# First projection of the HGRN mixer: loads, hi/lo splits and matmuls interleaved by half

A Trainium2 kernel in raw Bass, reviewed for correctness before it was run.

## The reference

~~~python
import jax
import jax.numpy as jnp
from jax import lax
import numpy as np
D_MODEL = 1024
BATCH = 1
SEQ = 256
DEPTH = 2
DEC_BATCH = 8
DEC_SEQ = 1
PAST_LEN = 2048
PAGE_SIZE = 128
N_EVEN = (DEPTH + 1) // 2
N_ODD = DEPTH // 2
ALPHA = (2 * DEPTH) ** 0.25
BETA = (8 * DEPTH) ** -0.25
LN_EPS = 1e-5
MIX_WIDTH = D_MODEL
A_HEADS = 4
A_DK = 128
A_DV = 128
A_WIDTH = A_HEADS * A_DV
A_CHUNK = 64
B_WIDTH = MIX_WIDTH - A_WIDTH
POOL_SIZES = (2, 4, 8, 16)
B_GROUPS = len(POOL_SIZES)
B_GW = B_WIDTH // B_GROUPS
POOL_CTX = max(POOL_SIZES) - 1
IN_A_WIDTH = 2 * A_HEADS * A_DK + 2 * A_WIDTH + B_WIDTH
C_HEADS = 16
C_KV_HEADS = 2
C_GROUP = C_HEADS // C_KV_HEADS
C_HD = 64
WINDOW = 128
C_SCALE = C_HD ** -0.5
IN_C_WIDTH = (C_HEADS + 2 * C_KV_HEADS) * C_HD
N_MEM = 256
M_HEADS = 4
M_HD = D_MODEL // M_HEADS
M_SCALE = M_HD ** -0.5
PEER_HEADS = 8
N_KEYS = 128
N_EXPERTS = N_KEYS * N_KEYS
PEER_DQ = 256
PEER_TOPK = 16
PEER_BLOCK = 128
kernel_name = 'hybrid_hgrn2_pool_swa_peer_step'
F32 = jnp.float32
def layer_norm(x, g, b):
    xf = x.astype(F32)
    mu = jnp.mean(xf, -1, keepdims=True)
    var = jnp.mean(jnp.square(xf - mu), -1, keepdims=True)
    return ((xf - mu) * lax.rsqrt(var + LN_EPS) * g.astype(F32) + b.astype(F32)).astype(x.dtype)
def post_norm(x, h, g, b):
    return layer_norm(ALPHA * x + h.astype(x.dtype), g, b)
def gla_chunked(q, k, v, log_f, s0):
    B, T, H, _ = q.shape
    DV = v.shape[-1]
    c = min(A_CHUNK, T)
    n = -(-T // c)
    tp = n * c
    def prep(a):
        a = jnp.pad(a.astype(F32), ((0, 0), (0, tp - T), (0, 0), (0, 0)))
        return jnp.moveaxis(a.reshape(B, n, c, H, a.shape[-1]), 1, 0)
    causal = jnp.tril(jnp.ones((c, c), bool))[None, :, :, None, None]
    def step(s, inp):
        qc, kc, vc, gc = inp
        b = jnp.cumsum(gc, axis=1)
        o_inter = jnp.einsum('bthk,bhkv->bthv', qc * jnp.exp(b), s)
        diff = b[:, :, None] - b[:, None, :]
        decay = jnp.where(causal, jnp.exp(jnp.minimum(diff, 0.0)), 0.0)
        att = jnp.einsum('bthk,bshk,btshk->bths', qc, kc, decay)
        o_intra = jnp.einsum('bths,bshv->bthv', att, vc)
        bl = b[:, -1]
        s_new = jnp.exp(bl)[..., None] * s + jnp.einsum('bshk,bshv->bhkv', kc * jnp.exp(bl[:, None] - b), vc)
        return s_new, o_inter + o_intra
    s_fin, o = lax.scan(step, s0.astype(F32), (prep(q), prep(k), prep(v), prep(log_f)))
    o = jnp.moveaxis(o, 0, 1).reshape(B, tp, H, DV)[:, :T]
    return o, s_fin
def pool_mixer(u, ctx, pos0, pool_w, pool_scale):
    B, T, W = u.shape
    ue = jnp.concatenate([ctx.astype(u.dtype), u], axis=1)
    cs = jnp.cumsum(ue.astype(F32), axis=1)
    cs = jnp.concatenate([jnp.zeros((B, 1, W), F32), cs], axis=1)
    pos = pos0 + jnp.arange(T)
    outs = []
    for gi, w in enumerate(POOL_SIZES):
        sl = slice(gi * B_GW, (gi + 1) * B_GW)
        hi = cs[:, POOL_CTX + 1:POOL_CTX + 1 + T, sl]
        lo = cs[:, POOL_CTX + 1 - w:POOL_CTX + 1 - w + T, sl]
        cnt = jnp.minimum(pos + 1, w).astype(F32)[None, :, None]
        outs.append((hi - lo) / cnt - u[:, :, sl].astype(F32))
    pooled = jnp.stack(outs, axis=2)
    y = jnp.einsum('btgc,gcd->btgd', pooled, pool_w.astype(F32)).reshape(B, T, W) * pool_scale.astype(F32)
    return y.astype(u.dtype), ue[:, -POOL_CTX:]
def hgrn_pool_mixer(x, a_idx, w_in, gamma, norm_g, pool_w, pool_scale, w_out, s0, pool_ctx, pos0):
    B, T, _ = x.shape
    proj = jnp.einsum('btd,de->bte', x, w_in)
    qk_w = A_HEADS * A_DK
    q, f, i, g, u = jnp.split(proj, [qk_w, 2 * qk_w, 2 * qk_w + A_WIDTH, 2 * qk_w + 2 * A_WIDTH], axis=-1)
    lb = jnp.cumsum(jax.nn.softmax(gamma.astype(F32), axis=0), axis=0)[a_idx]
    fg = lb + (1.0 - lb) * jax.nn.sigmoid(f.astype(F32))
    heads = lambda a, d: a.reshape(B, T, A_HEADS, d)
    o, s_new = gla_chunked(heads(jax.nn.silu(q.astype(F32)), A_DK), heads(1.0 - fg, A_DK),
                           heads(i, A_DV), heads(jnp.log(fg), A_DK), s0)
    o = o * lax.rsqrt(jnp.mean(jnp.square(o), -1, keepdims=True) + LN_EPS)
    o = (o.reshape(B, T, A_WIDTH) * norm_g.astype(F32) * jax.nn.silu(g.astype(F32))).astype(x.dtype)
    pooled, ctx_new = pool_mixer(u, pool_ctx, pos0, pool_w, pool_scale)
    out = jnp.einsum('bte,ed->btd', jnp.concatenate([o, pooled], axis=-1), w_out)
    return out, s_new.astype(s0.dtype), ctx_new
def sink_softmax(s, mask, sink):
    s = jnp.where(mask, s, -jnp.inf)
    m = jnp.maximum(jnp.max(s, -1, keepdims=True), sink)
    p = jnp.exp(s - m)
    return p / (jnp.sum(p, -1, keepdims=True) + jnp.exp(sink - m))
def swa_banded(q, k, v, sink):
    B, T = q.shape[:2]
    nb = -(-T // WINDOW)
    tp = nb * WINDOW
    padt = lambda a: jnp.pad(a, ((0, 0), (0, tp - T)) + ((0, 0),) * (a.ndim - 2))
    qb = padt(q).reshape(B, nb, WINDOW, C_KV_HEADS, C_GROUP, C_HD)
    kb = padt(k).reshape(B, nb, WINDOW, C_KV_HEADS, C_HD)
    vb = padt(v).reshape(B, nb, WINDOW, C_KV_HEADS, C_HD)
    prev = lambda a: jnp.pad(a, ((0, 0), (1, 0), (0, 0), (0, 0), (0, 0)))[:, :-1]
    kk = jnp.concatenate([prev(kb), kb], axis=2)
    vv = jnp.concatenate([prev(vb), vb], axis=2)
    s = jnp.einsum('bnqhgd,bnkhd->bnhgqk', qb, kk).astype(F32) * C_SCALE
    qi = jnp.arange(WINDOW)[:, None]
    kj = jnp.arange(2 * WINDOW)[None, :]
    band = (kj > qi) & (kj <= qi + WINDOW)
    first = (jnp.arange(nb)[:, None, None] > 0) | (kj >= WINDOW)[None]
    mask = (band[None] & first)[None, :, None, None]
    p = sink_softmax(s, mask, sink[None, None, :, :, None, None])
    o = jnp.einsum('bnhgqk,bnkhd->bnqhgd', p.astype(vv.dtype), vv)
    return o.reshape(B, tp, C_KV_HEADS, C_GROUP, C_HD)[:, :T]
def swa_with_buffer(q, kk, vv, sink):
    T = q.shape[1]
    s = jnp.einsum('bqhgd,bkhd->bhgqk', q, kk).astype(F32) * C_SCALE
    qi = jnp.arange(T)[:, None]
    kj = jnp.arange(WINDOW + T)[None, :]
    mask = ((kj > qi) & (kj <= qi + WINDOW))[None, None, None]
    p = sink_softmax(s, mask, sink[None, :, :, None, None])
    return jnp.einsum('bhgqk,bkhd->bqhgd', p.astype(vv.dtype), vv)
def swa_mixer(x, w_in, sinks, w_out, cache_k=None, cache_v=None):
    B, T, _ = x.shape
    proj = jnp.einsum('btd,de->bte', x, w_in)
    q, k, v = jnp.split(proj, [C_HEADS * C_HD, (C_HEADS + C_KV_HEADS) * C_HD], axis=-1)
    q = q.reshape(B, T, C_KV_HEADS, C_GROUP, C_HD)
    k = k.reshape(B, T, C_KV_HEADS, C_HD)
    v = v.reshape(B, T, C_KV_HEADS, C_HD)
    sink = sinks.astype(F32).reshape(C_KV_HEADS, C_GROUP)
    if cache_k is None:
        o = swa_banded(q, k, v, sink)
        new_k, new_v = k[:, -WINDOW:], v[:, -WINDOW:]
    else:
        kk = jnp.concatenate([cache_k.astype(k.dtype), k], axis=1)
        vv = jnp.concatenate([cache_v.astype(v.dtype), v], axis=1)
        o = swa_with_buffer(q, kk, vv, sink)
        new_k, new_v = kk[:, -WINDOW:], vv[:, -WINDOW:]
    out = jnp.einsum('bte,ed->btd', o.reshape(B, T, C_HEADS * C_HD), w_out)
    return out, new_k, new_v
def mem_kv(mem, w_kv):
    B, M, _ = mem.shape
    k, v = jnp.split(jnp.einsum('bmd,de->bme', mem, w_kv), 2, axis=-1)
    return k.reshape(B, M, M_HEADS, M_HD), v.reshape(B, M, M_HEADS, M_HD)
def cross_attn(x, mk, mv, w_q, w_o):
    B, T, _ = x.shape
    q = jnp.einsum('btd,de->bte', x, w_q).reshape(B, T, M_HEADS, M_HD)
    s = jnp.einsum('bthd,bmhd->bhtm', q, mk.astype(q.dtype)).astype(F32) * M_SCALE
    p = jax.nn.softmax(s, axis=-1)
    o = jnp.einsum('bhtm,bmhd->bthd', p.astype(q.dtype), mv.astype(q.dtype))
    return jnp.einsum('bte,ed->btd', o.reshape(B, T, M_HEADS * M_HD), w_o)
def peer_ffn(x, w_q, subkeys, u_tab, v_tab):
    B, T, D = x.shape
    xt = x.reshape(B * T, D)
    n = xt.shape[0]
    nb = -(-n // PEER_BLOCK)
    xt = jnp.pad(xt, ((0, nb * PEER_BLOCK - n), (0, 0))).reshape(nb, PEER_BLOCK, D)
    def one_block(xb):
        q = jnp.einsum('td,de->te', xb, w_q).reshape(PEER_BLOCK, PEER_HEADS, 2, PEER_DQ // 2)
        s = jnp.einsum('thpc,hpkc->thpk', q, subkeys).astype(F32)
        v1, i1 = lax.top_k(s[:, :, 0], PEER_TOPK)
        v2, i2 = lax.top_k(s[:, :, 1], PEER_TOPK)
        cand = (v1[..., :, None] + v2[..., None, :]).reshape(PEER_BLOCK, PEER_HEADS, PEER_TOPK * PEER_TOPK)
        cidx = (i1[..., :, None] * N_KEYS + i2[..., None, :]).reshape(PEER_BLOCK, PEER_HEADS, PEER_TOPK * PEER_TOPK)
        top_s, sel = lax.top_k(cand, PEER_TOPK)
        eidx = jnp.take_along_axis(cidx, sel, axis=-1).reshape(PEER_BLOCK, PEER_HEADS * PEER_TOPK)
        gates = jax.nn.softmax(top_s, axis=-1).reshape(PEER_BLOCK, PEER_HEADS * PEER_TOPK)
        h = jax.nn.gelu(jnp.einsum('td,ted->te', xb, u_tab[eidx]).astype(F32))
        w = (gates * h).astype(xb.dtype)
        return jnp.einsum('te,ted->td', w, v_tab[eidx])
    y = lax.map(one_block, xt).reshape(nb * PEER_BLOCK, D)[:n]
    return y.reshape(B, T, D)
def setup_inputs(seed: int = 0) -> dict:
    key = jax.random.key(seed)
    ks = jax.random.split(key, 40)
    nrm = lambda k, shape, scale: jax.random.normal(k, shape, F32) * scale
    d = D_MODEL
    w_in_c = jnp.concatenate([
        nrm(ks[13], (N_ODD, d, (C_HEADS + C_KV_HEADS) * C_HD), d ** -0.5),
        nrm(ks[14], (N_ODD, d, C_KV_HEADS * C_HD), d ** -0.5 * BETA)], axis=-1)
    mem_wkv = jnp.concatenate([
        nrm(ks[18], (DEPTH, d, M_HEADS * M_HD), d ** -0.5),
        nrm(ks[19], (DEPTH, d, M_HEADS * M_HD), d ** -0.5 * BETA)], axis=-1)
    return {
        'x_prompt': nrm(ks[0], (BATCH, SEQ, d), 1.0),
        'x_sample': nrm(ks[1], (DEC_BATCH, DEC_SEQ, d), 1.0),
        'mem_prompt': nrm(ks[2], (BATCH, N_MEM, d), 1.0),
        'state_hgrn': nrm(ks[3], (N_EVEN, DEC_BATCH, A_HEADS, A_DK, A_DV), 0.5),
        'state_pool': nrm(ks[4], (N_EVEN, DEC_BATCH, POOL_CTX, B_WIDTH), 1.0),
        'cache_swa_k': nrm(ks[5], (N_ODD, DEC_BATCH, WINDOW, C_KV_HEADS, C_HD), 1.0),
        'cache_swa_v': nrm(ks[6], (N_ODD, DEC_BATCH, WINDOW, C_KV_HEADS, C_HD), 1.0),
        'cache_mem_k': nrm(ks[7], (DEPTH, DEC_BATCH, N_MEM, M_HEADS, M_HD), 1.0),
        'cache_mem_v': nrm(ks[8], (DEPTH, DEC_BATCH, N_MEM, M_HEADS, M_HD), 0.5),
        'w_in_a': nrm(ks[9], (N_EVEN, d, IN_A_WIDTH), d ** -0.5),
        'hgrn_gamma': nrm(ks[10], (N_EVEN + 1, A_HEADS * A_DK), 0.5),
        'hgrn_norm_g': 1.0 + nrm(ks[11], (N_EVEN, A_WIDTH), 0.05),
        'pool_w': nrm(ks[12], (N_EVEN, B_GROUPS, B_GW, B_GW), B_GW ** -0.5),
        'pool_scale': 1.0 + nrm(ks[20], (N_EVEN, B_WIDTH), 0.05),
        'w_out_a': nrm(ks[21], (N_EVEN, MIX_WIDTH, d), MIX_WIDTH ** -0.5 * BETA),
        'w_in_c': w_in_c,
        'attn_sinks': nrm(ks[15], (N_ODD, C_HEADS), 1.0),
        'w_out_c': nrm(ks[16], (N_ODD, C_HEADS * C_HD, d), (C_HEADS * C_HD) ** -0.5 * BETA),
        'mem_wq': nrm(ks[17], (DEPTH, d, M_HEADS * M_HD), d ** -0.5),
        'mem_wkv': mem_wkv,
        'mem_wo': nrm(ks[22], (DEPTH, M_HEADS * M_HD, d), (M_HEADS * M_HD) ** -0.5 * BETA),
        'peer_wq': nrm(ks[23], (DEPTH, d, PEER_HEADS * PEER_DQ), d ** -0.5),
        'peer_subkeys': nrm(ks[24], (DEPTH, PEER_HEADS, 2, N_KEYS, PEER_DQ // 2), (PEER_DQ // 2) ** -0.5),
        'peer_u': nrm(ks[25], (DEPTH, N_EXPERTS, d), d ** -0.5),
        'peer_v': nrm(ks[26], (DEPTH, N_EXPERTS, d), BETA),
        'ln_g': 1.0 + nrm(ks[27], (DEPTH, 3, d), 0.05),
        'ln_b': nrm(ks[28], (DEPTH, 3, d), 0.02),
    }
def reference(x_prompt, x_sample, mem_prompt, state_hgrn, state_pool, cache_swa_k, cache_swa_v,
              cache_mem_k, cache_mem_v, w_in_a, hgrn_gamma, hgrn_norm_g, pool_w, pool_scale, w_out_a,
              w_in_c, attn_sinks, w_out_c, mem_wq, mem_wkv, mem_wo, peer_wq, peer_subkeys, peer_u,
              peer_v, ln_g, ln_b):
    yp, ys = x_prompt, x_sample
    bp = x_prompt.shape[0]
    hgrn_p, hgrn_s, pool_p, pool_s = [], [], [], []
    swa_kp, swa_ks, swa_vp, swa_vs = [], [], [], []
    mem_kp, mem_vp = [], []
    for l in range(DEPTH):
        if l % 2 == 0:
            a = l // 2
            s0 = jnp.zeros((bp, A_HEADS, A_DK, A_DV), yp.dtype)
            ctx0 = jnp.zeros((bp, POOL_CTX, B_WIDTH), yp.dtype)
            hp, sp_new, cp_new = hgrn_pool_mixer(yp, a, w_in_a[a], hgrn_gamma, hgrn_norm_g[a], pool_w[a],
                                                 pool_scale[a], w_out_a[a], s0, ctx0, 0)
            hs, ss_new, cs_new = hgrn_pool_mixer(ys, a, w_in_a[a], hgrn_gamma, hgrn_norm_g[a], pool_w[a],
                                                 pool_scale[a], w_out_a[a], state_hgrn[a], state_pool[a], PAST_LEN)
            hgrn_p.append(sp_new)
            hgrn_s.append(ss_new)
            pool_p.append(cp_new)
            pool_s.append(cs_new)
        else:
            c = l // 2
            hp, kp_new, vp_new = swa_mixer(yp, w_in_c[c], attn_sinks[c], w_out_c[c])
            hs, ks_new, vs_new = swa_mixer(ys, w_in_c[c], attn_sinks[c], w_out_c[c], cache_swa_k[c], cache_swa_v[c])
            swa_kp.append(kp_new)
            swa_ks.append(ks_new)
            swa_vp.append(vp_new)
            swa_vs.append(vs_new)
        yp = post_norm(yp, hp, ln_g[l, 0], ln_b[l, 0])
        ys = post_norm(ys, hs, ln_g[l, 0], ln_b[l, 0])
        mk, mv = mem_kv(mem_prompt, mem_wkv[l])
        mem_kp.append(mk)
        mem_vp.append(mv)
        yp = post_norm(yp, cross_attn(yp, mk, mv, mem_wq[l], mem_wo[l]), ln_g[l, 1], ln_b[l, 1])
        ys = post_norm(ys, cross_attn(ys, cache_mem_k[l], cache_mem_v[l], mem_wq[l], mem_wo[l]), ln_g[l, 1], ln_b[l, 1])
        yp = post_norm(yp, peer_ffn(yp, peer_wq[l], peer_subkeys[l], peer_u[l], peer_v[l]), ln_g[l, 2], ln_b[l, 2])
        ys = post_norm(ys, peer_ffn(ys, peer_wq[l], peer_subkeys[l], peer_u[l], peer_v[l]), ln_g[l, 2], ln_b[l, 2])
    return (yp, ys, jnp.stack(hgrn_p), jnp.stack(hgrn_s), jnp.stack(pool_p), jnp.stack(pool_s),
            jnp.stack(swa_kp), jnp.stack(swa_ks), jnp.stack(swa_vp), jnp.stack(swa_vs),
            jnp.stack(mem_kp), jnp.stack(mem_vp))
_drawn_inputs = setup_inputs
def setup_inputs(seed=0):
    import zlib
    import numpy as np
    out = dict(_drawn_inputs(seed))
    spreads = {}
    factors = {'attn_sinks': 8.0}
    for name, (base, spread) in spreads.items():
        noise = np.random.default_rng([zlib.crc32(name.encode()), seed]).standard_normal(out[name].shape)
        drawn = base * np.exp(spread * noise) if base else spread * noise
        out[name] = jnp.asarray(drawn.astype(out[name].dtype))
    for name, factor in factors.items():
        out[name] = (out[name] * factor).astype(out[name].dtype)
    return out
~~~

## The kernel before

This version passed the check below.

Parts that the change does not touch are left out, as marked.

~~~python
from contextlib import ExitStack
import concourse.bass as bass
from concourse import mybir
F32 = mybir.dt.float32
F32R = mybir.dt.float32r
F16 = mybir.dt.float16
U32 = mybir.dt.uint32
ALU = mybir.AluOpType
ACT = mybir.ActivationFunctionType
AX = mybir.AxisListType.X
P = 128
D = 1024
DC = D // P
TP = 256
TS = 8
T = TP + TS
TX = T + 2
LAYERS = 2
ALPHA = float((2 * LAYERS) ** 0.25)
EPS = 1e-5
HEADS_A = 4
BLK = 16
CHUNK = 64
LEVELS = tuple(1 << i for i in range(6))
POOL_SIZES = (2, 4, 8, 16)
CTX = 15
KV = 2
HEADS_C = 16
HD = 64
MH = 4
MHD = 256
NMEM = 256
PH = 8
TOPK = 16
NKEYS = 128
LOWEST = -3.0e38
SLOTS = 4
HC = DC // 2
KEYS_LATER = 3
C_ID, C_ONE, C_MEAN, C_HEAD, C_IOTA = (n * P for n in range(5))
C_MASK = 5 * P
C_EPS = C_MASK + 3 * P
C_BLK = C_EPS + 1
C_END = C_BLK + P // BLK
# ... lines 45 to 61 left out
class Step:
    def __init__(self, nc, io, top):
        self.nc, self.io = nc, io
        self.sb = lambda name, shape, dt=F32, ctx=top: ctx.enter_context(nc.sbuf_tensor(name, shape, dt))
# ... lines 66 to 78 left out
        self.ps = top.enter_context(nc.psum_tensor("banks", [P, 8, 512], F32))
        self.slab_ready = [nc.alloc_semaphore(f"slab_ready{s}") for s in range(SLOTS)]
        self.product_done = nc.alloc_semaphore("projection_product_done")
        self.slab_hi_ready = nc.alloc_semaphore("projection_slab_hi_ready")
        self.slab_lo_ready = [nc.alloc_semaphore(f"projection_slab_lo{g}_ready") for g in range(2)]
        self.half_product_done = nc.alloc_semaphore("projection_half_product_done")
        self.split_number = {}
        self.mixed_split = (None, None)
        self.u_split = nc.alloc_semaphore("u_half_slab_split")
        self.u_product = nc.alloc_semaphore("u_half_product_done")
        self.v_split = nc.alloc_semaphore("v_half_slab_split")
        self.stored = nc.alloc_semaphore("outputs_stored")
        self.constants_ready = nc.alloc_semaphore("constants_ready")
        self.vector_done = nc.alloc_semaphore("vector_instruction_done")
        self.scalar_done = nc.alloc_semaphore("scalar_instruction_done")
        self.gpsimd_done = nc.alloc_semaphore("gpsimd_instruction_done")
# ... lines 95 to 97 left out
        self.hidden = nc.dram_tensor("decoded_hidden", (P, NKEYS * TS), F32, kind="Internal").ap()
# ... lines 99 to 126 left out
    def sem(self, name):
        s = self.nc.alloc_semaphore(name)
# ... lines 129 to 139 left out
    def slot_free(self, sp, n):
# ... lines 141 to 143 left out
        if kind == "projection":
            sp.wait_ge(self.product_done, k + 1)
        else:
            sp.wait_ge(self.u_product if kind == "u" else self.v_split, 2 * (k + 1))
    def load_until(self, sp, end):
        for n in range(self.loaded, min(end, len(self.slabs))):
            _, _, src, k = self.slabs[n]
# ... lines 151 to 182 left out
def number_slabs(step, first, count):
    for n in range(first, first + count):
        step.split_number.setdefault(n, len(step.split_number))
def split_high(step, act, n):
    nc, k = step.nc, step.split_number[n]
    step.wait_slab(act, n)
    for g in range(2):
        if n - 2 in step.split_number:
            if g == 0:
                act.wait_ge(step.half_product_done, step.split_number[n - 2] + 1)
            else:
                act.wait_ge(step.product_done, step.product_count(n - 2))
        cs = slice(g * HC, (g + 1) * HC)
        nc.scalar.activation(step.slab_hi[:, (k + 1) % 2, cs], step.slab(n)[:, cs], ACT.Copy).then_inc(step.slab_hi_ready, 1)
def split_low(step, engine, n, halves):
    nc, k = step.nc, step.split_number[n]
    for g in halves:
        cs = slice(g * HC, (g + 1) * HC)
        engine.wait_ge(step.slab_hi_ready, 2 * k + g + 1)
        (nc.gpsimd if engine is nc.gpsimd else nc.vector).tensor_tensor(
            step.ring_lo[:, n % SLOTS, cs], step.slab(n)[:, cs], step.slab_hi[:, (k + 1) % 2, cs].bitcast(F32),
            ALU.subtract).then_inc(step.slab_lo_ready[g], 1)
def slabs_split(step, pool, n, halves=(0,)):
    for g in halves:
        pool.wait_ge(step.slab_lo_ready[g], step.split_number[n] + 1)
def product(step, pe, n, bank, s_part=None, operand=None, width=T, between=None, s_from=0, s_ahead=None):
    nc, k = step.nc, step.split_number[n]
# ... lines 210 to 212 left out
    for c in range(DC):
        if c % HC == 0:
            pe.wait_ge(step.slab_lo_ready[c // HC], k + 1)
        if s_part is not None and c >= s_from:
            pe.wait_ge(s_part, c + 1 - s_from)
# ... lines 218 to 222 left out
        if c == HC - 1:
            last.then_inc(step.half_product_done, 1)
        if between is not None and c == between[0]:
            between[1]()
    last.then_inc(step.product_done, 1)
QUERY_BANKS = 6
MEAN_BANK, VAR_BANK = 6, 7
class Fold:
    def __init__(self, step, layer, which, count, room, split=0, chunks=0, operand=None, first_bank=3, mixed=(None, None)):
        self.operand, self.first_bank = operand or step.operand, first_bank
        self.mixed_written, self.ahead_split = mixed
# ... lines 234 to 267 left out
    def tensor(self, pe, late=None):
# ... lines 269 to 271 left out
        def mean_product():
            pe.wait_ge(self.added, DC - 2)
            nc.tensor.matmul(mean, step.mean_d, self.total, start=True, stop=False)
            pe.wait_ge(self.res, DC)
            nc.tensor.matmul(mean, step.mean_d, step.x[:, DC - 1, :], start=False, stop=True).then_inc(self.mean, 1)
        for j in range(DC):
            if j >= 3:
# ... lines 279 to 294 left out
    def scalar(self, act, result, scale, after, before_last=None):
# ... lines 296 to 315 left out
        def columns(k):
            act.wait_ge(step.product_done, step.product_count(self.query + k))
            nc.scalar.activation(self.columns[:, k, :], step.ps[:, self.bank(k), T:TX], ACT.Copy,
                                 scale=scale).then_inc(self.cols, 1)
# ... lines 320 to 351 left out
    def vector(self, dve, result, scale, after, ready=None):
        step, nc = self.step, self.step.nc
        hi, lo = step.operand
        for c in range(self.chunks, DC):
            dve.wait_ge(self.mixed_hi, c + 1 - self.chunks)
            nc.vector.tensor_tensor(lo[:, c, :], step.mixed[:, c, :], hi[:, c, :].bitcast(F32),
                                    ALU.subtract).then_inc(self.mixed_lo, 1)
            if c == self.chunks + HC - 1 and not self.split:
                split_low(step, dve, self.base, (1,))
        dve.wait_ge(self.mixed_hi, DC + 1 - self.chunks)
        nc.vector.tensor_tensor(step.later[:, 1, :, T:TX], step.ln[:, self.sub].rearrange("p w c -> p c w"),
                                step.later[:, 0, :, T:TX].bitcast(F32), ALU.subtract)
# ... lines 364 to 371 left out
        for j in range(DC):
            if j:
                scaled(j - 1)
            if j < DC - 1:
                split_low(step, dve, self.base + j + 2, (1,))
            dve.wait_ge(step.product_done, step.product_count(self.base + j))
            nc.vector.scalar_tensor_tensor(out=step.x[:, j, :], in0=step.x[:, j, :], scalar=ALPHA,
                                           in1=step.ps[:, j % 3, 0:T], op0=ALU.mult, op1=ALU.add).then_inc(self.res, 1)
# ... lines 380 to 385 left out
        split_low(step, dve, self.query + 2, (1,))
        split_low(step, dve, self.query + 3, (1,))
        dve.wait_ge(self.std, 1)
        nc.vector.reciprocal(step.rstd[:], step.rstd[:]).then_inc(self.rstd_ready, 1)
# ... lines 390 to 393 left out
        dve.wait_ge(self.rstd_ready, 3)
        split_low(step, dve, self.query + 4, (1,))
        def correct(k):
            dve.wait_ge(self.cols, k + 1)
# ... lines 398 to 401 left out
        correct(0)
        split_low(step, dve, self.query + 5, (1,))
        correct(1)
        done = 2
        for n in range(6, self.count):
            split_low(step, dve, self.query + n, (1,))
            while done < self.corrected_before(n):
                correct(done)
# ... lines 410 to 414 left out
    def gpsimd(self, pool):
        step, nc = self.step, self.step.nc
        x = step.x
        for j in range(DC + self.count):
            if j >= self.split:
                split_low(step, pool, self.base + j, (0,))
            c = j - 2
            if 1 <= c < DC - 1:
# ... lines 423 to 428 left out
EARLY_VALUES = (2, 3, 4)
LATE_VALUES = (5, 6, 7, 0, 1)
VALUE_ORDER = EARLY_VALUES + LATE_VALUES
def attention_to_peer_query(step, layer, block):
    nc, io, ps = step.nc, step.io, step.ps
    L = f"_{layer}"
    ck, cv = step.cache
    NR = P // MH
    NQ = 2 * PH
# ... lines 438 to 452 left out
    rstd_first, rstd_second = step.rstd, flat[:, 16 * T:17 * T]
    xh, xl = step.operand
    scale = MHD ** -0.5
    nothing = lambda n: None
# ... lines 457 to 461 left out
    with ExitStack() as c1:
# ... lines 463 to 500 left out
        def _(sp):
            sp.wait_ge(step.stored, 16 * step.stores)
            for j in range(2 * DC):
                step.load_until(sp, first.base + j + 1 + SLOTS)
                if j >= KEYS_LATER and j - KEYS_LATER < TS:
                    step.load_keys(sp, layer, j - KEYS_LATER)
# ... lines 507 to 512 left out
            for j in range(DC + NQ):
                step.load_until(sp, second.base + j + 1 + SLOTS)
                if j == DC:
                    sp.dma_start(keys, io["subkeys"][layer]).then_inc(keys_ready, 16)
        @block.gpsimd
        def _(pool):
            first.gpsimd(pool)
            pool.wait_ge(step.product_done, step.product_count(first.base + DC - 1))
            nc.clear_and_free_semaphores(step.mixer_sems)
            nc.gpsimd.memset(own, 0.0).then_inc(s_zero, 1)
# ... lines 523 to 529 left out
            pool.wait_ge(s_zero, 1)
            split_low(step, pool, second.base, (0,))
            split_low(step, pool, second.base + 1, (0,))
            second.gpsimd(pool)
        s_hi = step.sem("u_hi_ready" + L)
# ... lines 535 to 631 left out
        def _(act):
# ... lines 633 to 672 left out
            act.wait_ge(s_t, MH)
            split_high(step, act, second.base)
            act.wait_ge(s_vs, 1)
            nc.scalar.activation(ss[:], ps[:, 6, 0:MHD], ACT.Copy).then_inc(s_so, 1)
            head_high(3)
            split_high(step, act, second.base + 1)
            def normed(n):
                j = n - 1
                if 0 <= j < DC:
# ... lines 682 to 684 left out
                    act.wait_ge(s_n, j + 1)
                    nc.scalar.activation(xh[:, j, :], step.x[:, j, :], ACT.Copy).then_inc(s_xh, 1)
            step.rstd = rstd_second
            def first_u_high():
# ... lines 689 to 696 left out
        def _(dve):
# ... lines 698 to 731 left out
            head_low(2)
            split_low(step, dve, second.base, (1,))
            dve.wait_ge(s_sot, 1)
            turned = ps[:, 7, 0:256].rearrange("p (d h r) -> p d r h", d=2, h=MH)[:, :, 0:TS]
# ... lines 736 to 739 left out
            head_low(3)
            split_low(step, dve, second.base + 1, (1,))
            def scaled_and_low(n):
                if n < DC:
                    nc.vector.tensor_tensor(step.x[:, n, :], step.x[:, n, :], rstd_second, ALU.mult).then_inc(s_x, 1)
                j = n - 2
                if 0 <= j < DC:
                    dve.wait_ge(s_xh, j + 1)
                    nc.vector.tensor_tensor(xl[:, j, :], step.x[:, j, :], xh[:, j, :].bitcast(F32),
                                            ALU.subtract).then_inc(s_xl, 1)
            step.rstd = rstd_second
# ... lines 751 to 753 left out
class MemoryProducts:
# ... lines 755 to 775 left out
    def copy(self, act, k):
        step, nc = self.step, self.step.nc
        act.wait_ge(step.product_done, step.product_count(self.base + k))
        if k < DC:
            nc.scalar.activation(step.mem_k[:, k, :], self.bank(k)[:, 0:NMEM], ACT.Copy).then_inc(self.read, 1)
# ... lines 781 to 790 left out
def hgrn_pool_mixer(step, layer):
    nc, io, ps = step.nc, step.io, step.ps
    H4 = HEADS_A
    NP, NS = H4 * TP, H4 * TS
    base = step.used
    with ExitStack() as ctx:
# ... lines 797 to 823 left out
        NB = 3
# ... lines 825 to 859 left out
                                                      in1=pairs(src, i)[:, :, two], op0=ALU.min, op1=ALU.mult)
            last.then_inc(s_op, 1)
        params = step.sem("mixer_params_ready")
        late = step.sem("mixer_late_params_ready")
        state_ready = step.sem("sample_state_loaded")
        ctx_ready = step.sem("pool_context_loaded")
        STATE_PARTS = 8
        lb, oml = lbt[:, 4, :], lbt[:, 5, :]
        memory = MemoryProducts(step, layer, base + 20, (mem_hi, mem_lo), 4)
        memory.values_T = values_T
        with ExitStack() as c1, nc.Block("mixer_in", no_gpsimd_drain=True) as block:
            sig = sb("sigmoids", [P, 2, T], c1)
            first_half = sb("token_in_first_half", [P, P // 2], c1)
            s_sig = step.sem("sigmoid_ready")
            s_use = step.sem("sigmoid_used")
            s_cp = step.sem("chunk_copied")
            s_low = step.sem("lower_bound_differences_ready")
            s_lexp = step.sem("lower_bound_exp_ready")
            x_ready = [step.sem(f"x_half_loaded{g}") for g in range(2)]
            x_split = step.sem("x_hi_ready")
            x_low = step.sem("x_lo_ready")
            mem_ready = step.sem("memory_loaded")
            s_mh = step.sem("memory_hi_ready")
            order = ["q"] * 4 + ["f"] * 4 + ["g"] * 4 + ["i"] * 4 + ["u"] * 4
            N_SIG = 12
            MEM_HI, MEM_LO = 4, 6
            number_slabs(step, base, 20 + 2 * DC + 2)
            xh, xl = step.operand
            x_halves = [slice(g * HC, (g + 1) * HC) for g in range(2)]
            @block.sync
            def _(sp):
                for g, cs in enumerate(x_halves):
                    sp.dma_start(step.x[:, cs], io["x"][:, cs]).then_inc(x_ready[g], 16)
                step.load_until(sp, base + 2)
                for dst, name in ((gam, "gamma"), (ng, "norm_g"), (psc, "pool_scale")):
                    sp.dma_start(dst[:], io[name]).then_inc(params, 16)
                step.load_until(sp, base + SLOTS)
                sp.dma_start(step.const[:], io["const"]).then_inc(step.constants_ready, 16)
                sp.dma_start(step.ln[:], io["ln"]).then_inc(step.constants_ready, 16)
                step.load_until(sp, base + 21 + SLOTS)
                sp.wait_ge(step.constants_ready, 32)
            @block.gpsimd
            def _(pool):
                late_loads = {1: (mem[:], io["mem"], mem_ready), 3: (smask[:], io["scan_mask"], late),
                              5: (inv[:], io["inv_count"], late), 7: (pw[:], io["pool_w"], late),
                              9: (s_ext[:, :, :, 0:CTX], io["pool_ctx"], ctx_ready)}
                PART = NS // STATE_PARTS
                for k in range(STATE_PARTS):
                    some = slice(k * PART, (k + 1) * PART)
                    late_loads[11 + k] = (s0[:, some], io["state"][:, some], state_ready)
                for j in range(22):
                    split_low(step, pool, base + j, (0,))
                    if j in late_loads:
                        dst, src, landed = late_loads[j]
                        pool.dma_start(dst, src).then_inc(landed, 16)
                    c = j - MEM_LO
                    if 0 <= c < DC:
                        pool.wait_ge(s_mh, c + 1)
                        nc.gpsimd.tensor_tensor(mem_lo[:, c], mem[:, c], mem_hi[:, c].bitcast(F32), ALU.subtract)
                step.link(pool, "gpsimd", nc.gpsimd.memset(u_ext[:, :, 0:CTX], 0.0))
                slabs_split(step, pool, base + 21)
            @block.tensor
            def _(pe):
                def first_product():
                    wh, wl = step.slab_hi[:, 1], step.ring_lo[:, base % SLOTS]
                    out = ps[:, 0, 0:T]
                    for c in range(DC):
                        if c % HC == 0:
                            pe.wait_ge(x_split, c // HC + 1)
                            pe.wait_ge(step.slab_hi_ready, c // HC + 1)
                        nc.tensor.matmul(out, wh[:, c, :], xh[:, c, :], start=(c == 0), stop=False)
                    for c in range(DC):
                        if c % HC == 0:
                            pe.wait_ge(x_low, c // HC + 1)
                        nc.tensor.matmul(out, wh[:, c, :], xl[:, c, :], start=False, stop=False)
                    for c in range(DC):
                        if c % HC == 0:
                            pe.wait_ge(step.slab_lo_ready[c // HC], 1)
                        last = nc.tensor.matmul(out, wl[:, c, :], xh[:, c, :], start=False, stop=(c == DC - 1))
                        if c == HC - 1:
                            last.then_inc(step.half_product_done, 1)
                    last.then_inc(step.product_done, 1)
                first_product()
                for j in range(1, 20):
                    if 4 <= j < N_SIG + 4:
                        pe.wait_ge(s_use, j - 3)
                    elif j >= N_SIG + 4:
                        pe.wait_ge(s_cp, j - 3 - N_SIG)
                    product(step, pe, base + j, j % 4)
                    if j == 18:
                        pe.wait_ge(s_cp, H4)
                        pe.wait_ge(s_kk, 1)
                        pe.wait_ge(step.constants_ready, 32)
                        for w, src in enumerate((vi, kk)):
                            last = nc.tensor.transpose(ps[0:NS, 6, w * P:(w + 1) * P], src[:, NP:NP + NS], step.ident)
                        last.then_inc(s_rT, 1)
                memory.product(pe, 0)
            @block.scalar
            def _(act):
                for g, cs in enumerate(x_halves):
                    act.wait_ge(x_ready[g], 16)
                    nc.scalar.activation(xh[:, cs], step.x[:, cs], ACT.Copy).then_inc(x_split, 1)
                split_high(step, act, base)
                split_high(step, act, base + 1)
                for j, what in enumerate(order):
                    split_high(step, act, base + j + 2)
                    if j == 0:
                        act.wait_ge(s_low, 1)
                        nc.scalar.activation(lbt[:, 1:3, :], lbt[:, 1:3, :], ACT.Exp).then_inc(s_lexp, 1)
                    c = j - MEM_HI
                    if 0 <= c < DC:
                        act.wait_ge(mem_ready, 16)
                        nc.scalar.activation(mem_hi[:, c], mem[:, c], ACT.Copy).then_inc(s_mh, 1)
                    act.wait_ge(step.product_done, step.product_count(base + j))
                    bank, h = ps[:, j % 4, :], j % 4
                    if j < N_SIG:
                        if j >= 2:
                            act.wait_ge(s_use, j - 1)
                        nc.scalar.activation(sig[:, j % 2, :], bank[:, 0:T], ACT.Sigmoid).then_inc(s_sig, 1)
                    elif what == "i":
                        nc.scalar.activation(vi[:, h * TP:(h + 1) * TP], bank[:, 0:TP], ACT.Copy)
                        nc.scalar.activation(vi[:, NP + h * TS:NP + (h + 1) * TS], bank[:, TP:T],
                                             ACT.Copy).then_inc(s_cp, 1)
                    else:
                        nc.scalar.activation(u_ext[:, h, CTX:CTX + TP], bank[:, 0:TP], ACT.Copy)
                        nc.scalar.activation(s_ext[:, h, :, CTX], bank[:, TP:T], ACT.Copy).then_inc(s_cp, 1)
                    if j == N_SIG:
                        act.wait_ge(s_use, N_SIG)
                        nc.scalar.activation(lf[:], fg[:], ACT.Ln).then_inc(s_ln, 1)
                    elif j == N_SIG + H4 + 1:
                        act.wait_ge(s_b, H4)
                        nc.scalar.activation(ecum[:], cum[:], ACT.Exp).then_inc(s_eb, 1)
                    elif j == N_SIG + H4 + 2:
                        act.wait_ge(s_kd, 1)
                        nc.scalar.activation(kd[:], kd[:], ACT.Exp).then_inc(s_ekd, 1)
                        exps(act, 0)
            @block.vector
            def _(dve):
                link = lambda ins, wait=True: step.link(dve, "vector", ins, wait)
                for g, cs in enumerate(x_halves):
                    dve.wait_ge(x_split, g + 1)
                    nc.vector.tensor_tensor(xl[:, cs], step.x[:, cs], xh[:, cs].bitcast(F32), ALU.subtract).then_inc(x_low, 1)
                split_low(step, dve, base, (1,))
                split_low(step, dve, base + 1, (1,))
                dve.wait_ge(params, 48)
                link(nc.vector.tensor_tensor(lbt[:, 0, :], gam[:, 0, :], gam[:, 1, :], ALU.max))
                nc.vector.tensor_tensor(lbt[:, 1:3, :], gam[:], lbt[:, 0:1, :].to_broadcast([P, 2, H4]),
                                        ALU.subtract).then_inc(s_low, 1)
                def lower_bound():
                    dve.wait_ge(s_lexp, 1)
                    link(nc.vector.tensor_tensor(lbt[:, 3, :], lbt[:, 1, :], lbt[:, 2, :], ALU.add))
                    link(nc.vector.reciprocal(lbt[:, 3, :], lbt[:, 3, :]))
                    link(nc.vector.tensor_tensor(lb, lbt[:, 1, :], lbt[:, 3, :], ALU.mult))
                    link(nc.vector.tensor_scalar(oml, lb, -1.0, 1.0, ALU.mult, ALU.add))
                def level_mask(i):
                    half = (LEVELS + (CHUNK,))[i]
                    halves = lambda ap: ap.rearrange("p (n two t) -> p n two t", two=2, t=half)
                    some = first_half[:, 0:P // (2 * half)]
                    link(nc.vector.reduce_sum(some, halves(step.ident)[:, :, 0, :], axis=AX))
                    link(nc.vector.tensor_copy(halves(lmask[:, i, :])[:, :, 1, :],
                                               some.unsqueeze(2).to_broadcast([P, P // (2 * half), half])))
                def decays(n):
                    if n == 0:
                        dve.wait_ge(late, 48)
                        link(nc.vector.memset(smask[:].rearrange("p (n b t) -> p n b t", b=CHUNK // BLK, t=BLK)[:, :, 1:, 0],
                                              1.0))
                        nc.vector.tensor_scalar(kk[:], fg[:], -1.0, 1.0, ALU.mult, ALU.add).then_inc(s_kk, 1)
                        dve.wait_ge(s_ln, 1)
                    elif n <= H4:
                        cols = slice((n - 1) * TP, n * TP)
                        nc.vector.tensor_tensor_scan(cum[:, cols], smask[:], lf[:, cols], 0.0, ALU.mult, ALU.add).then_inc(s_b, 1)
                    elif n == H4 + 1:
                        dve.wait_ge(s_b, H4)
                        chunks = lambda ap: ap[:, 0:NP].rearrange("p (n t) -> p n t", t=CHUNK)
                        ends = chunks(cum)[:, :, CHUNK - 1:CHUNK].to_broadcast([P, NP // CHUNK, CHUNK])
                        nc.vector.tensor_tensor(chunks(kd), ends, chunks(cum), ALU.subtract).then_inc(s_kd, 1)
                        difference(dve, 0)
                    elif n == H4 + 2:
# ... lines 1038 to 1043 left out
                for j, what in enumerate(order):
                    split_low(step, dve, base + j + 2, (1,))
                    if j == 0:
                        lower_bound()
# ... lines 1048 to 1067 left out
        with ExitStack() as c1, nc.Block("mixer_attention", no_gpsimd_drain=True) as block:
            NL = len(LEVELS)
# ... lines 1070 to 1082 left out
            W = CTX + TP
# ... lines 1084 to 1086 left out
            SPREAD = NS * P // 512
# ... lines 1088 to 1123 left out
            def _(sp):
                for k in range(2 * DC):
                    if k == 2:
                        sp.wait_ge(s_po, 1)
                        step.store(sp, io["pool_prompt"], pool_out[:, :, 0, :])
                        step.store(sp, io["pool_sample"], pool_out[:, :, 1:, :])
                    step.load_until(sp, base + k + 1 + SLOTS)
                    if k < DC:
                        sp.wait_ge(memory.read, k + 1)
# ... lines 1133 to 1142 left out
            def _(pe):
# ... lines 1144 to 1221 left out
                for h in range(H4):
                    for t in range(2):
                        last = nc.tensor.matmul(out[:, cell(h, t)], tok_v[:, t, h * P:(h + 1) * P], att[:, cell(h, t)],
                                                start=True, stop=(t == 0))
                        if t:
                            last = nc.tensor.matmul(out[:, cell(h, t)], state[:, 0, h, :], qe[:, cell(h, t)],
                                                    start=False, stop=True)
                    if h % 2:
                        last.then_inc(s_o, 1)
# ... lines 1231 to 1247 left out
            def _(act):
                def high_and_copy(k):
                    split_high(step, act, base + k + 2)
                    memory.copy(act, k)
                    memory.copy_transposed(act, k - 1)
# ... lines 1253 to 1300 left out
            def _(pool):
# ... lines 1302 to 1308 left out
                def own_queries():
                    nc.gpsimd.memset(fg[:, 0:NS * 32], 0.0).then_inc(s_oz, 1)
                    pool.wait_ge(s_oz, 1)
                    nc.gpsimd.tensor_copy(diagonal_q, by_fours(qs[:, NP:NP + NS])).then_inc(s_oq, 1)
                low = lambda k, halves: split_low(step, pool, base + k, halves)
                low(2, (0, 1))
                block_values(0)
# ... lines 1316 to 1429 left out
SAMPLE_AT = (4, 6, 8, 10)
CHUNKS_AHEAD = 6
def window_mixer(step, layer, block):
    nc, io, ps = step.nc, step.io, step.ps
    base = step.used
    with ExitStack() as ctx:
# ... lines 1436 to 1449 left out
        PAIRS = TS * KV
# ... lines 1451 to 1455 left out
        with ExitStack():
# ... lines 1457 to 1461 left out
            def _(sp):
                step.load_until(sp, base + 12 + SLOTS)
            @block.gpsimd
            def _(pool):
                for dst, name in ((snk[:], "sinks"), (mem[:], "mem")):
                    pool.dma_start(dst, io[name]).then_inc(late, 16)
                for j in range(2, 14):
                    split_low(step, pool, base + j, (0,))
                slabs_split(step, pool, base + 13)
            @block.vector
            def _(dve):
                for j in range(2, 14):
                    split_low(step, dve, base + j, (1,))
                    if j >= 10:
                        cs = slice(2 * (j - 10), 2 * (j - 9))
# ... lines 1477 to 1486 left out
            def _(act):
                for j in range(12):
                    split_high(step, act, base + j + 2)
                    if j >= 8:
                        cs = slice(2 * (j - 8), 2 * (j - 7))
                        act.wait_ge(late, 32)
                        nc.scalar.activation(mem_hi[:, cs], mem[:, cs], ACT.Copy).then_inc(s_mh, 1)
                    act.wait_ge(step.product_done, step.product_count(base + j))
                    if j < 8:
                        bank = ps[:, j % 4 if j else TokenNorm.FIRST_BANK, 0:T]
# ... lines 1497 to 1504 left out
        with ExitStack() as c1:
            NB = 3
# ... lines 1507 to 1542 left out
            QK = ((0, P), (P, 3 * P))
# ... lines 1544 to 1726 left out
            def _(act):
# ... lines 1728 to 1754 left out
                def chunk_high(c):
                    act.wait_ge(s_sx, 1)
                    act.wait_ge(s_oc, 2 * c + 2)
                    nc.scalar.activation(xh[:, c, :], step.mixed[:, c, :], ACT.Copy).then_inc(s_xc, 1)
                for h in range(HEADS_C):
                    head_exp(h)
# ... lines 1761 to 1782 left out
TILES = ((0, P), (P, TP))
def peer(step, layer, block, query):
    nc, io, ps = step.nc, step.io, step.ps
    L = f"_{layer}"
# ... lines 1787 to 1803 left out
PLAIN = 48
GROUP = 4
PIECES = 2
GATE_SCALE = 2.0 ** 14
GROUPS = TP // GROUP
FIRST_GROUPS = PLAIN + 4
LAST_GROUPS = NKEYS - 6
# ... lines 1811 to 1814 left out
def peer_up(step, layer, block, big, qT, scratch, query_part, row_index, row_gate, ahead):
    nc, io, ps = step.nc, step.io, step.ps
    L = f"_{layer}"
# ... lines 1818 to 1830 left out
    NB = 3
    GBANKS = 4
    UP_BANKS = (0, 1, 6)
    up_bank = lambda n: ps[:, UP_BANKS[(n - PLAIN) % 3], :] if n >= PLAIN else ps[:, n % 2, :]
    iota = ps[:, 7, 0:P]
    with ExitStack() as c1:
# ... lines 1837 to 1883 left out
        def _(pool):
            def split(i, s, first=False):
                for g in range(2):
                    pool.wait_ge(s_hi, 2 * (SLOTS * i + s) + g + 1)
# ... lines 1888 to 1984 left out
        def _(act):
            def high(i, s, g):
                if g == 0:
                    act.wait_ge(step.slab_ready[s], ready(i))
# ... lines 1989 to 2028 left out
            for n in range(PLAIN, NKEYS):
# ... lines 2030 to 2041 left out
                if n == NKEYS - 2:
                    act.wait_ge(s_ga, GROUPS)
                    nc.scalar.activation(wh[:], big[:, 0, 0:TP], ACT.Copy).then_inc(s_wh, 1)
                    step.wait_slab(act, base + NKEYS)
                    for g in range(2):
                        nc.scalar.activation(hi[:, g], step.slab(v_slot)[:, chunks_of(g), :], ACT.Copy).then_inc(s_vh, 1)
        @block.vector
        def _(dve):
# ... lines 2050 to 2060 left out
            def route(t, heads, score, chosen):
                NQ, H = 2 * heads, slice(0, heads)
# ... lines 2063 to 2199 left out
FIRST_GATED = next(n for n in range(NKEYS) if groups_before(n))
SAME_PLACE = 512
OWN_AT, VALUES_AT, SUM_FROM = 10, (12, 18), 22
DECODED_STD_AT, DECODED_NORM_AT = 30, 31
CYCLE = 6
PAIRS_FROM, PAIRS_END = 40, 124
PAIRS = (PAIRS_END - PAIRS_FROM) // CYCLE
SINGLES = NKEYS - 2 * PAIRS
MIXED_FROM = PAIRS_FROM - CYCLE + 2
JOINED_AT = PAIRS_END - CYCLE + 4
WHOLE_FROM = 27
# ... lines 2211 to 2219 left out
ACT_OF = {"a11": 0, "a12": 1, "a22": 2, "s3": 3, "s1": 4, "s2": 5, "s4": 6}
VAL_OF = {"t1": 0, "t3": 1, "t2": 2, "t4": 3, "b11": 4, "b21": 5, "b22": 6}
PAIR_PRODUCTS = (("a11", "b11", 4), ("a12", "b21", 0), ("s4", "b22", 1), ("s1", "t1", 5), ("s3", "t3", 7), ("s2", "t2", 6),
                 ("a22", "t4", 2))
PER_PAIR = len(PAIR_PRODUCTS)
def peer_down(step, layer, block, big, row_index, row_gate, ahead, s_read, s_gated, over):
    nc, io, ps = step.nc, step.io, step.ps
    L = f"_{layer}"
    base = step.used
    vb = step.slabs[base][1]
    HALF = D // 2
    NG = TOPK // 2
    NB = 4
# ... lines 2233 to 2242 left out
    FREED = -(-3 * D // T)
    TOKENS_AT = (13, 16, 19, 21, 23, 25)
    norm = TokenNorm(step, layer, z, small, base + SINGLES if layer + 1 < LAYERS else None)
    with ExitStack() as c1:
# ... lines 2247 to 2278 left out
        PASSED = -(-(high_at + PER_PAIR * HALF * 4 + 2 * D * 4 - big_at) // (4 * T))
        s_pl = [nc.alloc_semaphore(f"pair_slab{j}_ready{L}") for j in range(2)]
        s_t13 = nc.alloc_semaphore("pair_value_sums_of_two_ready" + L)
        s_t2 = nc.alloc_semaphore("pair_value_sum_of_three_ready" + L)
        s_t4 = nc.alloc_semaphore("pair_value_sum_of_four_ready" + L)
        s_ws = nc.alloc_semaphore("pair_w_sum_ready" + L)
        s_pvh = nc.alloc_semaphore("pair_v_hi_ready" + L)
        s_pvl = nc.alloc_semaphore("pair_v_lo_ready" + L)
        s_pwh = nc.alloc_semaphore("pair_w_hi_ready" + L)
        s_pwl = nc.alloc_semaphore("pair_w_lo_ready" + L)
        s_q = nc.alloc_semaphore("pair_product_ready" + L)
        s_q1c = nc.alloc_semaphore("pair_first_sum_copied" + L)
        s_cv = nc.alloc_semaphore("pair_sums_joined" + L)
# ... lines 2292 to 2369 left out
        def _(act):
            def high(n):
                step.wait_slab(act, base + n)
                for g in range(2):
# ... lines 2374 to 2671 left out
KEEP_BUSY = 14
TOKEN_TILES = ((0, P), (P, TP), (TP, T))
class TokenNorm:
    FIRST_BANK = 4
    def __init__(self, step, layer, z, small, next_slab):
        self.step, self.layer, self.z, self.small, self.next_slab = step, layer, z, small, next_slab
        self.sub = layer * 3 + 2
        HALF = D // 2
        self.halves = [slice(g * HALF, (g + 1) * HALF) for g in range(2)]
        L = f"_{layer}"
# ... lines 2682 to 2711 left out
    def vector(self, dve):
# ... lines 2713 to 2745 left out
        for c in range(DC // 2):
# ... lines 2747 to 2749 left out
            if self.next_slab is not None:
                dve.wait_ge(self.xa, c + 1)
                nc.vector.tensor_copy(xh[:, 2 * c, :], step.x[:, 2 * c, :]).then_inc(self.hi_v, 1)
                if c:
                    low(c - 1)
        if self.next_slab is not None:
            low(DC // 2 - 1)
    def tensor(self, pe):
        step, nc, z = self.step, self.step.nc, self.z
        def decoded(chunks):
            for j in chunks:
                nc.tensor.transpose(self.bank(j)[:, TP:T], z[2][:, j * P:(j + 1) * P], step.ident[0:TS, 0:TS])
        def turn(t, chunks):
            for j in chunks:
                last = nc.tensor.transpose(self.bank(j)[:, t * P:(t + 1) * P], z[t][:, j * P:(j + 1) * P], step.ident)
# ... lines 2765 to 2788 left out
        for g in range(2):
            pe.wait_ge(step.slab_lo_ready[g], k + 1)
        for c in range(DC):
            pe.wait_ge(self.hi_a if c % 2 else self.hi_v, c // 2 + 1)
# ... lines 2793 to 2796 left out
            if c == HC - 1:
                last.then_inc(step.half_product_done, 1)
        last.then_inc(step.product_done, 1)
    def scalar(self, act):
        step, nc, z = self.step, self.step.nc, self.z
# ... lines 2802 to 2820 left out
        for c in range(DC // 2):
# ... lines 2822 to 2824 left out
            if self.next_slab is not None:
                act.wait_ge(self.xv, c + 1)
                nc.scalar.activation(xh[:, j + 1, :], step.x[:, j + 1, :], ACT.Copy).then_inc(self.hi_a, 1)
    def gpsimd(self, pool, passed):
        step, nc = self.step, self.step.nc
# ... lines 2830 to 2841 left out
_PROJ_COUNTS = (20 + 16 + 8 + 8 + 8 + 16, 12 + 16 + 8 + 8 + 8 + 16)
_OUTS = {
# ... lines 2844 to 2872 left out
def kernel(**inputs):
# ... lines 2874 to 2876 left out
    a = {k: np.asarray(v) for k, v in inputs.items()}
    def chunks(m):
        return m.reshape(m.shape[0], -1, P).transpose(2, 1, 0)
    def slabs(w):
# ... lines 2881 to 2916 left out
    arrays["sinks"] = np.concatenate([np.tile(s, (P, 1)), np.tile(order, TS)[:, None]], 1)
    arrays = {k: np.ascontiguousarray(v) for k, v in arrays.items()}
    nc = bacc.Bacc("TRN2", target_bir_lowering=False, num_devices=1)
    io = {k: nc.dram_tensor(f"in_{k}", v.shape, F32, kind="ExternalInput").ap() for k, v in arrays.items()}
    for k, shape in _OUTS.items():
        io[k] = nc.dram_tensor(f"out_{k}", shape, F32, kind="ExternalOutput").ap()
# ... lines 2923 to 2941 left out
~~~

## The change

The kernel's opening product should start as soon as the first half of the activations and the first weight slab arrive, instead of waiting for all of both. The sync engine therefore issues x half 0, slab 0, x half 1, slab 1, and ScalarE and VectorE split the operands in that same order. TensorE takes the three partial products (high by high, high weights by low activations, low weights by high activations) half by half, in an order that follows the arrival of the pieces. The accumulation stays one group in bank 0, with the same completion semaphores as before.

~~~diff
--- before.py
+++ after.py
@@ -889,9 +889,9 @@
             @block.sync
             def _(sp):
                 for g, cs in enumerate(x_halves):
                     sp.dma_start(step.x[:, cs], io["x"][:, cs]).then_inc(x_ready[g], 16)
-                step.load_until(sp, base + 2)
+                    step.load_until(sp, base + g + 1)
                 for dst, name in ((gam, "gamma"), (ng, "norm_g"), (psc, "pool_scale")):
                     sp.dma_start(dst[:], io[name]).then_inc(params, 16)
                 step.load_until(sp, base + SLOTS)
                 sp.dma_start(step.const[:], io["const"]).then_inc(step.constants_ready, 16)
@@ -922,24 +922,29 @@
             def _(pe):
                 def first_product():
                     wh, wl = step.slab_hi[:, 1], step.ring_lo[:, base % SLOTS]
                     out = ps[:, 0, 0:T]
-                    for c in range(DC):
-                        if c % HC == 0:
-                            pe.wait_ge(x_split, c // HC + 1)
-                            pe.wait_ge(step.slab_hi_ready, c // HC + 1)
-                        nc.tensor.matmul(out, wh[:, c, :], xh[:, c, :], start=(c == 0), stop=False)
-                    for c in range(DC):
-                        if c % HC == 0:
-                            pe.wait_ge(x_low, c // HC + 1)
-                        nc.tensor.matmul(out, wh[:, c, :], xl[:, c, :], start=False, stop=False)
-                    for c in range(DC):
-                        if c % HC == 0:
-                            pe.wait_ge(step.slab_lo_ready[c // HC], 1)
-                        last = nc.tensor.matmul(out, wl[:, c, :], xh[:, c, :], start=False, stop=(c == DC - 1))
-                        if c == HC - 1:
-                            last.then_inc(step.half_product_done, 1)
-                    last.then_inc(step.product_done, 1)
+                    chunks = [range(g * HC, (g + 1) * HC) for g in range(2)]
+                    def high(g):
+                        pe.wait_ge(x_split, g + 1)
+                        pe.wait_ge(step.slab_hi_ready, g + 1)
+                        for c in chunks[g]:
+                            nc.tensor.matmul(out, wh[:, c, :], xh[:, c, :], start=(c == 0), stop=False)
+                    def low_activations(g):
+                        pe.wait_ge(x_low, g + 1)
+                        for c in chunks[g]:
+                            nc.tensor.matmul(out, wh[:, c, :], xl[:, c, :], start=False, stop=False)
+                    def low_weights(g):
+                        pe.wait_ge(step.slab_lo_ready[g], 1)
+                        for c in chunks[g]:
+                            last = nc.tensor.matmul(out, wl[:, c, :], xh[:, c, :], start=False, stop=(c == DC - 1))
+                        return last
+                    high(0)
+                    low_activations(0)
+                    high(1)
+                    low_weights(0).then_inc(step.half_product_done, 1)
+                    low_activations(1)
+                    low_weights(1).then_inc(step.product_done, 1)
                 first_product()
                 for j in range(1, 20):
                     if 4 <= j < N_SIG + 4:
                         pe.wait_ge(s_use, j - 3)
@@ -958,10 +963,9 @@
             def _(act):
                 for g, cs in enumerate(x_halves):
                     act.wait_ge(x_ready[g], 16)
                     nc.scalar.activation(xh[:, cs], step.x[:, cs], ACT.Copy).then_inc(x_split, 1)
-                split_high(step, act, base)
-                split_high(step, act, base + 1)
+                    split_high(step, act, base + g)
                 for j, what in enumerate(order):
                     split_high(step, act, base + j + 2)
                     if j == 0:
                         act.wait_ge(s_low, 1)
@@ -998,10 +1002,9 @@
                 link = lambda ins, wait=True: step.link(dve, "vector", ins, wait)
                 for g, cs in enumerate(x_halves):
                     dve.wait_ge(x_split, g + 1)
                     nc.vector.tensor_tensor(xl[:, cs], step.x[:, cs], xh[:, cs].bitcast(F32), ALU.subtract).then_inc(x_low, 1)
-                split_low(step, dve, base, (1,))
-                split_low(step, dve, base + 1, (1,))
+                    split_low(step, dve, base + g, (1,))
                 dve.wait_ge(params, 48)
                 link(nc.vector.tensor_tensor(lbt[:, 0, :], gam[:, 0, :], gam[:, 1, :], ALU.max))
                 nc.vector.tensor_tensor(lbt[:, 1:3, :], gam[:], lbt[:, 0:1, :].to_broadcast([P, 2, H4]),
                                         ALU.subtract).then_inc(s_low, 1)
~~~

## The check

The check is the build for the chip, then a run in the instruction-level simulator with its race detector on. The run must end, and the outputs must be finite and agree with the reference within bounds. The ways it can end:

A. it passes
B. a data race: two accesses to the same memory (SBUF, PSUM or DRAM) that nothing orders, a PSUM bank conflict among them
C. a semaphore race: a wait that different increments can meet, or an increment or clear that is not ordered with a wait and can change what the wait sees
D. deadlock or hang: instructions wait on each other for ever, whether the build finds the cycle, the simulator stops, or the run times out
E. NaN or inf turns up in an output or on the way
F. wrong values: finite, but they differ from the reference by more than the check allows
G. a read of memory that was never written or still holds another tile's data, or an access out of bounds
H. the build refuses the kernel: no space, an operand or instruction that the hardware rules do not allow, or a check of the builder such as low-precision accumulation
I. the chip stops the program with an error

## The review, before the run

**Weight high buffer reuse (most at risk).** `split_high` for slab `base + 2` overwrites `slab_hi[:, 1]`. Its first half goes in after `half_product_done` reaches 1, its second after `product_done`.
- In the old order, every read of `wh` preceded the `half_product_done` increment. Now `low_activations(1)` reads `wh[:, 4..7]` after it.
- The early permission covers only chunks 0 to 3. Their PE readers, `high(0)` and `low_activations(0)`, both precede `low_weights(0).then_inc(step.half_product_done, 1)`.
- Chunks 4 to 7 are held by `product_done`, which the final matmul of `low_weights(1)` increments.
- GpSimd also reads the first half in `split_low`. PE waited for `slab_lo_ready[0]` before `low_weights(0)`, so that read is ordered too.
- VectorE's read of the second half is ordered through `slab_lo_ready[1]` before `product_done`.

This place deserves the least trust, and it holds.

**Activation operands.**
- `high(g)` waits for `x_split >= g + 1`, and `low_activations(g)` for `x_low >= g + 1`.
- `low_weights(g)` reads `xh` half g, which `high(g)` has already awaited on the same engine.
- By product 1, PE has seen `x_split` 2 and `x_low` 2, so `product(step, pe, base + j, j % 4)` needs no further wait on x.

**Counts.**
- ScalarE increments `slab_hi_ready` in order. Slab 0 gives 1 and 2, slab 1 gives 3 and 4.
- PE waits for 1 and 2. GpSimd's half 0 waits for 1 and then 3. VectorE's half 1 waits for 2 and then 4, which is `2 * k + g + 1` in each case.
- `slab_lo_ready[0]` is incremented only by GpSimd in this block and `slab_lo_ready[1]` only by VectorE, so no wait can be met by another engine's increment.
- `half_product_done` and `product_done` still rise once each for the first product.

**Deadlock.**
- SP issues x0, slab 0, x1, slab 1 into empty slots. `load_until(sp, base + g + 1)` has an exclusive end, so it loads one slab per trip.
- ScalarE's chain is x0, slab 0, x1, slab 1, the order of issue.
- VectorE waits for `x_split` 1, `slab_hi_ready` 2, `x_split` 2 and `slab_hi_ready` 4, which is exactly ScalarE's order.
- PE needs those results plus GpSimd's first low half, and GpSimd needs only `slab_hi_ready` 1.
- ScalarE's later wait on `s_low` comes after `split_high(base + 2)`. VectorE reaches `s_low` before it needs slab 2, so no cycle forms.

**PSUM.** `start=(c == 0)` occurs once, in the first matmul issued. `stop=(c == DC - 1)` in `low_weights` is true only in the last matmul. No other group opens in bank 0 in between, so no `has_written` bits are cleared midway (the Trainium skill's PSUM page). ScalarE reads the bank only after `product_done`.

**Coverage.** Each of the three partial products takes chunks 0 to 7 exactly once, 24 matmuls as before. `wh` is `slab_hi[:, 1]`, matching `(k + 1) % 2` at k = 0, and `wl` is slot `base % SLOTS`.

**Same-engine hazards.** VectorE's `xl` writes and the `ring_lo` writes now alternate, but neither reads the other. ScalarE's alternating writes go to the separate tensors `xh` and `slab_hi`.

**Uninitialised reads.** VectorE's and GpSimd's reads of the slab follow ScalarE's `wait_slab` through `slab_hi_ready`. VectorE's reads of `step.x` follow `x_ready` through `x_split`.

**Build.** Shapes, dtypes and allocations are unchanged. `low_weights` returns its last matmul, so `then_inc` has an instruction to attach to.

**Numerics.** Only the fp32 order of summation within the first product changes. A top-k boundary could flip in the expert routing on such noise, but this is a small risk.

Chances: A 95%, B 1.5%, C 0.8%, D 0.8%, E 0.2%, F 1%, G 0.3%, H 0.3%, I 0.1%.

Forecast: A

## The result

The version passed the check. It also gave the right result on a Trainium2 chip.

## Which parts matter

Each of these was run through the same check:

- the change without its part at lines 893 to 893 (from `step.load_until(sp, base + 2)`) of the kernel before: passed the check
- the change without its part at lines 926 to 941 (from `for c in range(DC):`) of the kernel before: passed the check
- the change without its part at lines 962 to 963 (from `split_high(step, act, base)`) of the kernel before: passed the check

## Why

The version passed the check and gave the right result on a Trainium2 chip. The explanation rests on four places.

**Weight high buffer.** `first_product` reads `slab_hi[:, 1]`, and `split_high` for slab `base + 2` rewrites the same buffer.
- ScalarE may write chunks 0 to 3 after `act.wait_ge(step.half_product_done, step.split_number[n - 2] + 1)`, here 1. It may write chunks 4 to 7 after the wait on `product_done`.
- PE's reads of chunks 0 to 3 are `high(0)` and `low_activations(0)`. Both are issued before `low_weights(0).then_inc(step.half_product_done, 1)`.
- Matmuls complete in program order, as the PSUM page of the Trainium skill states, so the increment covers both reads.
- `low_activations(1)` reads chunks 4 to 7 after that increment, which is harmless because those chunks wait for `low_weights(1).then_inc(step.product_done, 1)`.
- GpSimd's read of the first half is covered by `pe.wait_ge(step.slab_lo_ready[g], 1)`, which PE passes before it increments. VectorE's read of the second half is covered the same way through `product_done`.

A small slip here would be to place `low_activations(0)` after the increment. ScalarE could then overwrite `wh` chunks 0 to 3 while PE read them, a data race (not run).

**One accumulation group.** `start=(c == 0)` is true only for the first matmul of `high(0)`, which is issued first. `stop=(c == DC - 1)` appears only in `low_weights` and is true only for the last matmul issued. Putting `low_activations(0)` ahead of `high(0)` would let the later start discard the products already in bank 0, and PE would read `wh` before it had waited for `slab_hi_ready` (not run).

**Semaphore counts.** ScalarE raises `slab_hi_ready` to 1 and 2 for slab `base`, then to 3 and 4 for `base + 1`. `split_low` waits for `2 * k + g + 1`, which is 1 and 2 for k = 0 and 3 and 4 for k = 1. The change moves the splits between the activation copies but keeps the slabs in the same relative order, so every count keeps its meaning. Doing slab `base + 1` before `base` would have let PE's wait for 1 be met by the wrong slab (not run).

**No cycle.** ScalarE's sequence is x half 0, slab 0, x half 1, slab 1, and it waits only on loads there. `n - 2` names a slab that was not numbered, since `first_product` takes buffer 1 and waits for a count of 1 on `slab_lo_ready`, which `product` writes as `k + 1`; so k = 0 for `base`, the first slab numbered. VectorE's waits on `x_split` and `slab_hi_ready` follow ScalarE, GpSimd's first low half waits for `slab_hi_ready` 1, and PE follows all three. Nothing upstream waits for PE until slab `base + 2`.

The runs with a part left out agree with this. Taking out the sync engine's part, the matmul part or the ScalarE part each still passed, so under this check none of these three new orders needed another of them in order to pass. With the old ScalarE order, VectorE only waits longer for slab 0.

The evidence leaves some things open. The VectorE part was not left out by itself (not run). No timing is shown, so nothing tells whether the first product starts sooner. The size of the rounding change from the new order of summation is not shown either, only that it stayed within the bounds.

## On a chip

The chip run gave the right result, so no difference between simulator and chip is known here. What one run leaves open is other arrival orders of the four loads. The DMA page of the Trainium skill says that only the full count of 16 means the data has landed, and the code waits for 16 on a separate `x_ready` semaphore for each half; the slab wait itself lies in lines left out.

## The review in hindsight

The forecast was right. The deciding step was listing the readers of `wh` by half: "Its PE readers, `high(0)` and `low_activations(0)`, both precede `low_weights(0).then_inc(step.half_product_done, 1)`", with the later reads held by `product_done`. That settled the one place where the reordering moved reads past a release. The review also checked the start and stop flags and the counts with numbers. The runs with a part left out do not contradict any step of it.

One gap is small. The deadlock section takes ScalarE's early splits as free of waits on PE without saying why. The reason is that `n - 2` is not in `split_number` for the first two slabs, so `split_high` skips its buffer waits.

## What to carry to other kernels

When matmuls are reordered by halves, list for each half every read of the shared operand, on every engine, and check that each one is ordered before the increment that lets the buffer be rewritten; reads on another engine need a semaphore for that. Check that the start flag sits on the first matmul issued and the stop flag on the last, in issue order and not in chunk order. Where producers are interleaved anew, confirm that counts on a shared semaphore still arrive in the order that the waiters assume.
